# A change to a kernel

A Trainium2 kernel in Tile. Each change is traced through the code before it is run; then its result is given, and at the end why.

## The inputs

From the reference program:

~~~python
D_MODEL = 1024
BATCH = 1
SEQ = 256
DEPTH = 2
M_HEADS = 4
M_QK_DIM = 128
M_V_DIM = 256
M_QK_WIDTH = M_HEADS * M_QK_DIM
M_V_WIDTH = M_HEADS * M_V_DIM
M_CHUNK = 64
CONV_K = 4
A_Q_HEADS = 16
A_KV_HEADS = 4
A_HEAD_DIM = 64
A_GROUP = A_Q_HEADS // A_KV_HEADS
A_Q_WIDTH = A_Q_HEADS * A_HEAD_DIM
A_KV_WIDTH = A_KV_HEADS * A_HEAD_DIM
WINDOW = 128
N_BUCKETS = 32
MAX_DISTANCE = 128
D_FF = 4 * D_MODEL
EPS = 1e-6
IN_SIZES = (2 * M_QK_WIDTH, M_V_WIDTH, M_V_WIDTH, M_HEADS, M_HEADS,
            A_Q_WIDTH, A_KV_WIDTH, A_KV_WIDTH, D_MODEL, D_MODEL)
N_IN = sum(IN_SIZES)
kernel_name = "hybrid_mlstm_swa_sink_t5bias_sqrelu"
_drawn_inputs = setup_inputs
def setup_inputs(seed: int = 0) -> dict:
    key = jax.random.key(seed)
    ks = jax.random.split(key, 20)
    f32 = jnp.float32
    nrm = lambda k, shape, s: jax.random.normal(k, shape, f32) * s
    return {
        "x": nrm(ks[0], (BATCH, SEQ, D_MODEL), 1.0),
        "norm_mix_g": 1.0 + nrm(ks[1], (DEPTH, D_MODEL), 0.05),
        "w_in": nrm(ks[2], (DEPTH, D_MODEL, N_IN), D_MODEL ** -0.5),
        "conv_w": nrm(ks[3], (DEPTH, CONV_K, 2 * M_QK_WIDTH), CONV_K ** -0.5),
        "conv_b": nrm(ks[4], (DEPTH, 2 * M_QK_WIDTH), 0.02),
        "b_igate": nrm(ks[5], (DEPTH, M_HEADS), 0.1),
        "b_fgate": jnp.linspace(3.0, 6.0, M_HEADS, dtype=f32)[None] + nrm(ks[6], (DEPTH, M_HEADS), 0.1),
        "mlstm_norm_g": 1.0 + nrm(ks[7], (DEPTH, M_V_WIDTH), 0.05),
        "attn_sinks": nrm(ks[8], (DEPTH, A_Q_HEADS), 0.5),
        "rel_bias": nrm(ks[9], (N_BUCKETS, A_Q_HEADS), 0.5),
        "w_branch_m": nrm(ks[10], (DEPTH, M_V_WIDTH, D_MODEL), M_V_WIDTH ** -0.5),
        "w_branch_a": nrm(ks[11], (DEPTH, A_Q_WIDTH, D_MODEL), A_Q_WIDTH ** -0.5),
        "w_out": nrm(ks[12], (DEPTH, D_MODEL, D_MODEL), D_MODEL ** -0.5),
        "norm_mlp_g": 1.0 + nrm(ks[13], (DEPTH, D_MODEL), 0.05),
        "w_up": nrm(ks[14], (DEPTH, D_MODEL, D_FF), D_MODEL ** -0.5),
        "w_down": nrm(ks[15], (DEPTH, D_FF, D_MODEL), D_FF ** -0.5),
        "final_norm_g": 1.0 + nrm(ks[16], (D_MODEL,), 0.05),
    }
def setup_inputs(seed=0):
    import zlib
    import numpy as np
    out = dict(_drawn_inputs(seed))
    spreads = {}
    factors = {'conv_b': 8.0, 'b_igate': 64.0, 'mlstm_norm_g': 2.995, 'attn_sinks': 6.683}
    for name, (base, spread) in spreads.items():
        noise = np.random.default_rng([zlib.crc32(name.encode()), seed]).standard_normal(out[name].shape)
        drawn = base * np.exp(spread * noise) if base else spread * noise
        out[name] = __import__('jax').numpy.asarray(drawn.astype(out[name].dtype))
    for name, factor in factors.items():
        out[name] = (out[name] * factor).astype(out[name].dtype)
    return out
~~~

## The kernel

This version passes the check below.

~~~python
import math
from contextlib import ExitStack
import numpy as np
import concourse.bass as bass
import concourse.tile as tile
from concourse import mybir
from concourse._compat import with_exitstack
from concourse.masks import make_identity
F32 = mybir.dt.float32
F32R = mybir.dt.float32r
BF16 = mybir.dt.bfloat16
AF = mybir.ActivationFunctionType
ALU = mybir.AluOpType
P = 128
T = 256
D = 1024
KT = D // P
DEPTH = 2
EPS = 1e-6
N_IN = 6664
MV0, MO0, GATE0, AQ0, AK0, GA0, GB0 = 1024, 2048, 3072, 3080, 4104, 4616, 5640
NEG = -1.0e30
NB_BUCKETS = 32
MAXD = 128
D_FF = 4096
def t5_bucket(n):
    max_exact = NB_BUCKETS // 2
    n = np.maximum(n, 0)
    large = max_exact + (
        np.log(np.maximum(n, 1) / max_exact) / np.log(MAXD / max_exact) * (NB_BUCKETS - max_exact)
    ).astype(np.int32)
    large = np.minimum(large, NB_BUCKETS - 1)
    return np.where(n < max_exact, n, large).astype(np.int32)
@with_exitstack
def trunk(ctx: ExitStack, tc: tile.TileContext, x, norm_mix_g, w_in, conv_w, conv_b, b_igate, b_fgate,
          mlstm_norm_g, attn_sinks, rel_bias, w_branch_m, w_branch_a, w_out, norm_mlp_g, w_up, w_down,
          final_norm_g, out):
    nc = tc.nc
    const = ctx.enter_context(tc.tile_pool(name="const", bufs=1))
    wp = ctx.enter_context(tc.tile_pool(name="wp", bufs=1))
    act = ctx.enter_context(tc.tile_pool(name="act", bufs=1))
    ps = ctx.enter_context(tc.tile_pool(name="ps", bufs=1, space=bass.MemoryType.PSUM))
    dram = ctx.enter_context(tc.tile_pool(name="dram", bufs=1, space=bass.MemoryType.DRAM))
    E = mybir.EngineType
    ctx.enter_context(tc.manual_schedule(engines={E.PE, E.Activation, E.DVE, E.SP, E.Pool}))
    n_names = [0]
    def nm(s):
        n_names[0] += 1
        return f"{s}_{n_names[0]}"
    def psA():
        return ps.tile([P, 512], F32, tag="A", bufs=4, name=nm("pa"))
    def psB():
        return ps.tile([P, 512], F32, tag="B", bufs=4, name=nm("pb"))
    def tmp():
        return act.tile([P, 512], F32, tag="tmp", bufs=4, name=nm("tmp"))
    def small():
        return act.tile([P, 8], F32, tag="small", bufs=32, name=nm("sm"))
    def big8(shape=(P, 2, D), dtype=F32):
        return act.tile(list(shape), dtype, tag="big8", bufs=4, name=nm("b8"))
    def xT_tiles(tag):
        if tag == "big8":
            return big8((P, KT, T), F32R), big8((P, KT, T), F32R)
        return (act.tile([P, KT, T], F32R, tag=tag + "h", bufs=1, name=nm("xh")),
                act.tile([P, KT, T], F32R, tag=tag + "l", bufs=1, name=nm("xl")))
    N_RAW, N_SPL, AHEAD = 4, 7, 4
    pieces, pc, last_use, raws = [], {}, {}, {}
    n_dma, n_split = [0], [0]
    def piece(w, kt, c0):
        def load(raw):
            nc.sync.dma_start(raw[:, :1024], w[kt * P : (kt + 1) * P, c0 : c0 + 1024])
        pieces.append((load, 1024))
        return len(pieces) - 1
    def half_piece(w, k2, c0):
        def load(raw):
            nc.sync.dma_start(raw[:, :1024].rearrange("p (k c) -> p k c", k=2),
                              w[k2 * 256 : (k2 + 1) * 256, c0 : c0 + 512].rearrange("(k p) c -> p k c", p=P))
        pieces.append((load, 1024))
        return len(pieces) - 1
    def kv_piece(w, k2):
        def load(raw):
            rv = raw.rearrange("p (k c) -> p k c", k=2)
            wv = w[k2 * 256 : (k2 + 1) * 256, :].rearrange("(k p) c -> p k c", p=P)
            nc.sync.dma_start(rv[:, :, 0:512], wv[:, :, AK0 : AK0 + 512])
            nc.sync.dma_start(rv[:, :, 512:520], wv[:, :, GATE0 : GATE0 + 8])
        pieces.append((load, 1040))
        return len(pieces) - 1
    def pump_dma():
        j = n_dma[0]
        if j < len(pieces):
            raws[j] = wp.tile([P, 1040], F32, tag="raw", bufs=N_RAW, name=nm("raw"))
            pieces[j][0](raws[j])
            n_dma[0] += 1
    los = []
    def pump_lo():
        for j in los:
            raw, n = raws.pop(j), pieces[j][1]
            hi, lo = pc[j]
            nc.vector.tensor_tensor(lo[:, :n], raw[:, :n], hi[:, :n].bitcast(F32), op=ALU.subtract)
            pump_dma()
        los.clear()
    def pump_lo_part(a, b):
        for j in los:
            hi, lo = pc[j]
            nc.vector.tensor_tensor(lo[:, a:b], raws[j][:, a:b], hi[:, a:b].bitcast(F32), op=ALU.subtract)
    def pump_lo_done():
        for j in los:
            raws.pop(j)
            pump_dma()
        los.clear()
    def pump_hi(s, target):
        while n_split[0] <= min(target, len(pieces) - 1):
            j = n_split[0]
            if j >= N_SPL and last_use[j - N_SPL] >= s:
                return
            if j not in raws:
                return
            raw, n = raws[j], pieces[j][1]
            hi = wp.tile([P, 1040], F32R, tag="hi", bufs=N_SPL, name=nm("hi"))
            lo = wp.tile([P, 1040], F32R, tag="lo", bufs=N_SPL, name=nm("lo"))
            nc.scalar.copy(hi[:, :n], raw[:, :n])
            pc[j] = (hi, lo)
            los.append(j)
            n_split[0] += 1
    def pump_split(s, target):
        while True:
            n0 = n_split[0]
            pump_hi(s, target)
            pump_lo()
            if n_split[0] == n0:
                return
    slots = []
    side = {}
    def slot(units, post=()):
        slots.append((units, list(post)))
        i = len(slots) - 1
        for need, _ in units:
            for p_ in need:
                last_use[p_] = i
        return i
    late, limits, tails = {}, {}, {}
    def at(i, f):
        side.setdefault(i, []).append(f)
    last = {}
    def at_last(i, f):
        last.setdefault(i, []).append(f)
    def at_late(i, f):
        late.setdefault(i, []).append(f)
    def run_slots():
        for s, (units, post) in enumerate(slots):
            for f in side.get(s, ()):
                f()
            need = [p_ for n, _ in units for p_ in n]
            target = (max(need) if need else n_split[0] - 1 - AHEAD) + AHEAD
            target = min(target, limits.get(s, target))
            pump_hi(s, target)
            for f in late.get(s, ()):
                f()
            pump_lo()
            pump_split(s, target)
            for f in last.get(s, ()):
                f()
            for _, emit in units:
                emit()
            for f in post:
                f()
    def xs(st, key, xT, pid, kt, tt, hf, first, last, w0=0, n=512):
        def emit():
            xh, xl = st[xT]
            wh, wl = pc[pid]
            b = st[key][:, :n]
            s = slice(tt * P, (tt + 1) * P)
            c = slice(w0 + hf * 512, w0 + hf * 512 + n)
            nc.tensor.matmul(b, xh[:, kt, s], wh[:, c], start=first, stop=False)
            nc.tensor.matmul(b, xh[:, kt, s], wl[:, c], start=False, stop=False)
            nc.tensor.matmul(b, xl[:, kt, s], wh[:, c], start=False, stop=last)
        return ([pid], emit)
    def ws(st, key, half, xT, pid, kt, wc, first, last):
        def emit():
            xh, xl = st[xT]
            wh, wl = pc[pid]
            o = st[key][:, half * T : (half + 1) * T]
            c = slice(wc, wc + P)
            nc.tensor.matmul(o, wh[:, c], xh[:, kt, :], start=first and half == 0, stop=False, skip_group_check=True)
            nc.tensor.matmul(o, wh[:, c], xl[:, kt, :], start=False, stop=False, skip_group_check=True)
            nc.tensor.matmul(o, wl[:, c], xh[:, kt, :], start=False, stop=last, skip_group_check=True)
        return ([pid], emit)
    def call(f):
        return ([], f)
    def xs_group(st, bkey, xT, w, c0, head="k", tail="k", k0=0, first=True, last=True, alloc=True):
        pid = [piece(w, k0 + k, c0) for k in range(8)]
        start = len(slots)
        tails[start] = tail
        def u(k, tt, hf):
            return xs(st, (bkey, tt, hf), xT, pid[k], k, tt, hf, first and k == 0, last and k == 7)
        for g, order in ((0, head), (4, tail)):
            ks = range(g, g + 4)
            if order == "k":
                sl = [[u(k, tt, hf) for tt in (0, 1) for hf in (0, 1)] for k in ks]
            elif order == "t":
                sl = [[u(k, tt, hf) for k in kk for hf in (0, 1)] for tt in (0, 1) for kk in (ks[:2], ks[2:])]
            elif order == "th":
                sl = [[u(k, tt, hf) for k in ks] for tt in (0, 1) for hf in (0, 1)]
            elif order == "ht":
                sl = [[u(k, tt, hf) for k in ks] for hf in (0, 1) for tt in (0, 1)]
            for x_ in sl:
                slot(x_)
        if alloc:
            at(start, lambda: st.update({(bkey, tt, hf): psA() for tt in (0, 1) for hf in (0, 1)}))
        return start
    def ws_slot(st, bkey, xT, w, kt, c0, alloc=psA):
        pid = piece(w, kt, c0)
        i = slot([ws(st, (bkey, m // 2), m % 2, xT, pid, kt, m * P, kt == 0, kt == KT - 1) for m in range(8)])
        if kt == 0:
            at(i, lambda: st.update({(bkey, m): alloc() for m in range(4)}))
        return i
    def ws_group(st, bkey, xT, w, c0, tail="b", head="k"):
        start = len(slots)
        tails[start] = tail
        pid = [piece(w, kt, c0) for kt in range(KT)]
        def u(k, b, hf):
            return ws(st, (bkey, b), hf, xT, pid[k], k, (2 * b + hf) * P, k == 0, k == KT - 1)
        for g, order in ((0, head), (4, tail)):
            ks = range(g, g + 4)
            if order == "k":
                for k in ks:
                    slot([u(k, b, hf) for b in range(4) for hf in range(2)])
            elif order == "p":
                for kk in (ks[:2], ks[2:]):
                    for bb in ((0, 1), (2, 3)):
                        slot([u(k, b, hf) for b in bb for k in kk for hf in range(2)])
            else:
                for b in range(4):
                    slot([u(k, b, hf) for k in ks for hf in range(2)])
        at(start, lambda: st.update({(bkey, b): psA() for b in range(4)}))
        return start
    def after(i, f):
        slots[i][1].append(f)
    def by_bank(s, f):
        for i, (tt, hf) in enumerate(((0, 0), (0, 1), (1, 0), (1, 1))):
            after(s + 4 + i if tails[s] != "k" else s + 7, lambda tt=tt, hf=hf: f(tt, hf))
    def by_ws_bank(s, f):
        for b in range(4):
            after(s + 4 + b if tails[s] != "k" else s + 7, lambda b=b: f(b))
    def evac_split(pt, hi, lo, scale=None):
        if scale is None:
            nc.scalar.copy(hi, pt)
            nc.vector.tensor_tensor(lo, pt, hi.bitcast(F32), op=ALU.subtract)
        else:
            nc.scalar.activation(hi, pt, AF.Copy, scale=scale)
            nc.vector.scalar_tensor_tensor(lo, pt, scale, hi.bitcast(F32), op0=ALU.mult, op1=ALU.subtract)
    def transpose_half(src, xT, tt, hf, scale=None):
        pt = psB()
        for j in range(4):
            nc.tensor.transpose(pt[:, j * P : (j + 1) * P], src[:, j * P : (j + 1) * P], ident)
        s = (slice(None), slice(4 * hf, 4 * hf + 4), slice(tt * P, (tt + 1) * P))
        evac_split(pt.rearrange("p (k t) -> p k t", k=4), xT[0][s], xT[1][s], scale)
    def hc(hf):
        return slice(hf * 512, (hf + 1) * 512)
    class Norm:
        def __init__(self, tt):
            self.tt = tt
            self.ss = small()
            self.xn = {}
        def square(self, hf, eng="act"):
            j = tmp()
            xs_ = X[:, self.tt, hc(hf)]
            a = self.ss[:, hf : hf + 1]
            if eng == "act":
                nc.scalar.activation(j, xs_, AF.Square, scale=1.0 / 32, accum_out=a)
            else:
                nc.vector.tensor_tensor_reduce(j, xs_, xs_, 1.0 / D, 0.0, op0=ALU.mult, op1=ALU.add, accum_out=a)
        def rstd(self):
            ms, self.r = small(), small()
            nc.vector.tensor_scalar(ms[:, :1], self.ss[:, 0:1], EPS, self.ss[:, 1:2], op0=ALU.add, op1=ALU.add)
            nc.gpsimd.tensor_tensor(self.r[:, :1], ms[:, :1], mhalf[:, :1], op=ALU.pow)
        def scale(self, hf, g):
            self.xn[hf] = tmp()
            nc.vector.scalar_tensor_tensor(self.xn[hf], X[:, self.tt, hc(hf)], self.r[:, :1], g(hf), op0=ALU.mult,
                                           op1=ALU.mult)
        def tr(self, hf, xT):
            transpose_half(self.xn[hf], xT, self.tt, hf)
    X = const.tile([P, 2, D], F32, name="X")
    xv = x[0].rearrange("(t p) d -> p t d", p=P)
    gtiles = {}
    def load_g(key, src):
        t = act.tile([P, D], F32, tag="g", bufs=1, name=nm("g"))
        nc.gpsimd.dma_start(t, src.partition_broadcast(P))
        gtiles[key] = t
    def g_of(key):
        return lambda hf: gtiles[key][:, hc(hf)]
    ident = const.tile([P, P], F32, name="ident")
    identb = const.tile([P, P], BF16, name="identb")
    mhalf = const.tile([P, 1], F32, name="mhalf")
    ones = const.tile([P, 1], F32, name="ones")
    mask = const.tile([P, P], BF16, name="mask")
    sel = const.tile([P, 4], F32R, name="sel")
    Rs = const.tile([P, 384], F32R, name="Rs")
    cw = const.tile([P, 80], F32, name="cw")
    gb_bias = const.tile([P, 2, 8], F32, name="gb_bias")
    sink = const.tile([P, 2, 16], F32, name="sink")
    nsink = const.tile([P, 2, 16], F32, name="nsink")
    biasT = const.tile([P, 16, T], F32, name="biasT")
    vm = const.tile([P, 2, 4, 257], F32, name="vm")
    S0 = {}
    N_WARM = (26, 16, 8)
    def small_loads():
        S0["b8"] = big8()
        rows = S0["rows"] = S0["b8"][:80, 0, 0:P]
        rb = S0["rb"] = const.tile([NB_BUCKETS, 16], F32, name="rb")
        nc.sync.dma_start(rb, rel_bias)
        for l in range(DEPTH):
            nc.sync.dma_start(gb_bias[:, l, 0:4], b_igate[l].partition_broadcast(P))
            nc.sync.dma_start(gb_bias[:, l, 4:8], b_fgate[l].partition_broadcast(P))
            nc.sync.dma_start(sink[:, l, :], attn_sinks[l].partition_broadcast(P))
            nc.sync.dma_start(rows[40 * l : 40 * l + 32, :], conv_w[l].rearrange("j (m c) -> (j m) c", c=P))
            nc.sync.dma_start(rows[40 * l + 32 : 40 * l + 40, :], conv_b[l].rearrange("(m c) -> m c", c=P))
    def setup_start():
        grow = big8()[:8, 0, 0:P]
        nc.sync.dma_start(X[:, 0, 0:512], xv[:, 0, 0:512])
        nc.sync.dma_start(X[:, 0, 512:], xv[:, 0, 512:])
        nc.sync.dma_start(grow, norm_mix_g[0].rearrange("(k c) -> k c", c=P))
        for i in range(N_RAW):
            if i == 3:
                nc.sync.dma_start(X[:, 1, :], xv[:, 1, :])
            pump_dma()
        small_loads()
        nc.vector.memset(mhalf, -0.5)
        nc.vector.memset(ones, 1.0)
        j = small()
        nc.scalar.activation(j[:, 0:1], mhalf, AF.Exp)
        make_identity(nc, ident)
        nc.vector.memset(mask, 0.0)
        pw = psA()
        for _ in range(N_WARM[0]):
            nc.tensor.matmul(pw[:, :P], mask, mask, start=True, stop=True)
        pg = psA()
        nc.tensor.transpose(pg[:, :8], grow, ident[:8, :8])
        S0["gcol"] = const.tile([P, KT], F32, name="gcol")
        S0["pg"], S0["pw"] = pg, pw
        for _ in range(N_WARM[1]):
            nc.tensor.matmul(pw[:, :P], mask, mask, start=True, stop=True)
    def setup_small():
        nc.vector.tensor_copy(identb, ident)
        nc.gpsimd.affine_select(
            out=mask, in_=mask, pattern=[[1, P]], compare_op=ALU.is_ge, fill=NEG, base=0, channel_multiplier=-1)
        nc.gpsimd.memset(vm[:, :, :, 256:257], 1.0)
        z = tmp()
        nc.gpsimd.memset(z, 0.0)
        nc.scalar.copy(Rs, z[:, 0:384])
        for r in (0, 32):
            nc.gpsimd.affine_select(out=z[r : r + 32, 0:4], in_=z[r : r + 32, 0:4], pattern=[[-1, 4]],
                                    compare_op=ALU.not_equal, fill=1.0, base=0, channel_multiplier=1)
        nc.scalar.copy(sel, z[:, 0:4])
    def setup_cols():
        pt = psB()
        nc.tensor.transpose(pt[:, :80], S0["rows"], ident[:80, :80])
        nc.vector.tensor_copy(cw, pt[:, :80])
        pt = psB()
        nc.tensor.transpose(pt[:16, :NB_BUCKETS], S0["rb"], ident[:NB_BUCKETS, :NB_BUCKETS])
        nc.vector.tensor_scalar(nsink, sink, -1.0, None, op0=ALU.mult)
        rbT = const.tile([16, NB_BUCKETS], F32, name="rbT")
        nc.vector.tensor_scalar(rbT, pt[:16, :NB_BUCKETS], -1.0, None, op0=ALU.mult)
        Et = S0["b8"][:16, 1, 0:384]
        nc.gpsimd.memset(Et, -NEG)
        bk = t5_bucket(np.arange(P))
        nc.gpsimd.tensor_copy(Et[:, 127 : 127 + 16], rbT[:, 0:16])
        for b in range(16, NB_BUCKETS):
            idx = np.nonzero(bk == b)[0]
            if len(idx):
                lo, n = int(idx[0]), len(idx)
                nc.gpsimd.tensor_copy(Et[:, 127 + lo : 127 + lo + n], rbT[:, b : b + 1].to_broadcast([16, n]))
        ed = dram.tile([16, 384], F32, name="ed")
        nc.gpsimd.dma_start(ed, Et)
        S0["ed"], S0["tz"] = ed, [big8((P, 8, T)) for _ in range(2)]
    def load_bias(q):
        ed, tz = S0["ed"], S0["tz"][q // 2][:, q % 2 * 4 : q % 2 * 4 + 4, :]
        nc.sync.dma_start(tz, bass.AP(ed.tensor, ed.offset + q * 4 * 384, [[1, P], [384, 4], [1, T]]))
    def setup_bias(q):
        tz = S0["tz"][q // 2]
        rev = bass.AP(tz.tensor, tz.offset + (q % 2) * 4 * T + T - 1, [list(tz.ap[0]), [T, 4], [-1, T]])
        nc.scalar.copy(biasT[:, 4 * q : 4 * q + 4, :], rev)
    def boundary(st_prev, bkey, prev, st, xkey, nxt, gkey, xtag):
        def add(tt, hf):
            nc.vector.tensor_tensor(X[:, tt, hc(hf)], X[:, tt, hc(hf)], st_prev[(bkey, tt, hf)], op=ALU.add)
        N = {}
        def s0():
            N[0] = Norm(0)
            add(0, 0)
            N[0].square(0)
        def s1():
            add(0, 1)
            N[0].square(1)
            N[0].rstd()
            N[0].scale(0, g_of(gkey))
            N[0].scale(1, g_of(gkey))
        def s2():
            N[1] = Norm(1)
            add(1, 0)
        after(prev, s0)
        after(prev + 1, s1)
        after(prev + 2, s2)
        def mid(hf):
            if hf == 0:
                st[xkey] = xT_tiles(xtag)
            N[0].tr(hf, st[xkey])
        slots[prev + 3][0].insert(2, call(lambda: mid(0)))
        slots[prev + 3][0].insert(4, call(lambda: mid(1)))
        k3 = slots[nxt + 1][0][-1][0][0]
        def s3():
            add(1, 1)
            N[1].square(0)
            pump_hi(nxt, k3)
            N[1].square(1)
            pump_lo_part(0, 512)
            N[1].rstd()
            pump_lo_part(512, 1024)
            pump_lo_done()
            N[1].scale(0, g_of(gkey))
            N[1].scale(1, g_of(gkey))
        after(prev + 3, s3)
        limits[nxt] = limits[nxt + 1] = k3
        slots[nxt + 1][0].insert(2, call(lambda: N[1].tr(0, st[xkey])))
        slots[nxt + 1][0].insert(4, call(lambda: N[1].tr(1, st[xkey])))
    def first_norm(st, xtag, nxt):
        xh, xl = st["hT"] = xT_tiles(xtag)
        N = [Norm(0), Norm(1)]
        gcol, xn, pts = S0["gcol"], {}, {}
        def scale(tt, hf):
            xn[tt, hf] = tmp()
            nc.vector.tensor_scalar(xn[tt, hf], X[:, tt, hc(hf)], N[tt].r[:, :1], None, op0=ALU.mult)
        def tr(tt, hf):
            pts[tt, hf] = psB()
            for j in range(4):
                nc.tensor.transpose(pts[tt, hf][:, j * P : (j + 1) * P], xn[tt, hf][:, j * P : (j + 1) * P], ident)
        def hi(tt, ks):
            for k in ks:
                nc.scalar.activation(xh[:, k, tt * P : (tt + 1) * P], pts[tt, k // 4][:, k % 4 * P : (k % 4 + 1) * P],
                                     AF.Copy, scale=gcol[:, k : k + 1])
        def lo(tt, ks):
            for k in ks:
                s = slice(tt * P, (tt + 1) * P)
                nc.vector.scalar_tensor_tensor(xl[:, k, s], pts[tt, k // 4][:, k % 4 * P : (k % 4 + 1) * P],
                                               gcol[:, k : k + 1], xh[:, k, s].bitcast(F32), op0=ALU.mult,
                                               op1=ALU.subtract)
        N[0].square(0)
        N[0].square(1, "dve")
        N[0].rstd()
        nc.scalar.copy(gcol, S0["pg"][:, :8])
        pump_hi(0, 0)
        scale(0, 0)
        tr(0, 0)
        for _ in range(N_WARM[2]):
            nc.tensor.matmul(S0["pw"][:, :P], mask, mask, start=True, stop=True)
        pump_lo_part(0, 512)
        hi(0, (0, 1))
        lo(0, (0, 1))
        pump_lo_part(512, 1024)
        pump_lo_done()
        pump_hi(0, 1)
        hi(0, (2, 3))
        pump_lo()
        lo(0, (2, 3))
        pump_hi(0, 2)
        N[1].square(0)
        N[1].square(1)
        pump_lo()
        N[1].rstd()
        scale(0, 1)
        pump_hi(0, 3)
        scale(1, 0)
        pump_lo()
        scale(1, 1)
        def tr_all(tt, hf):
            tr(tt, hf)
            hi(tt, range(4 * hf, 4 * hf + 4))
            lo(tt, range(4 * hf, 4 * hf + 4))
        for i in range(4):
            limits[nxt + i] = 3 + max(0, i - 1)
        slots[nxt + 1][0].insert(2, call(lambda: tr_all(1, 0)))
        slots[nxt + 2][0].insert(1, call(lambda: tr_all(0, 1)))
        slots[nxt + 2][0].insert(4, call(lambda: tr_all(1, 1)))
    def mixer(l, ta, tb):
        w = w_in[l]
        st = {}
        s_mv = xs_group(st, "mv", "hT", w, MV0, head="t")
        def mv_evac(tt, hf):
            o = vm[:, tt, 2 * hf : 2 * hf + 2, 0:256]
            i = st[("mv", tt, hf)].rearrange("p (h c) -> p h c", h=2)
            if hf:
                nc.vector.tensor_copy(o, i)
            else:
                nc.scalar.copy(o, i)
        by_bank(s_mv, mv_evac)
        s_kv = len(slots)
        for k2 in range(4):
            pid = kv_piece(w, k2)
            units = []
            for kk in range(2):
                kt, w0 = 2 * k2 + kk, kk * 520
                f, e = kt == 0, kt == 7
                units += [ws(st, "kk", m, "hT", pid, kt, w0 + m * P, f, e) for m in range(2)]
                units += [xs(st, ("kv", tt), "hT", pid, kt, tt, 0, f, e, w0=w0 + 256, n=264) for tt in range(2)]
            slot(units)
        at(s_kv, lambda: st.update({("kv", 0): psA(), ("kv", 1): psA(), "kk": psA()}))
        def kv_evac():
            va = st["va"] = act.tile([P, 2, 256], F32, tag="va", bufs=1, name=nm("va"))
            gt = st["gt"] = act.tile([P, 2, 8], F32, tag="gt", bufs=1, name=nm("gt"))
            st["kraw"] = tmp()
            nc.scalar.copy(st["kraw"], st["kk"])
            for tt in range(2):
                nc.vector.tensor_tensor(gt[:, tt, :], st[("kv", tt)][:, 256:264], gb_bias[:, l, :], op=ALU.add)
                nc.vector.tensor_copy(va[:, tt, :], st[("kv", tt)][:, 0:256])
        after(s_kv + 3, kv_evac)
        def k_split():
            kh = st["kh"] = act.tile([P, 4, T], F32R, tag="kh", bufs=1, name=nm("kh"))
            kl = st["kl"] = act.tile([P, 4, T], F32R, tag="kl", bufs=1, name=nm("kl"))
            kr = st["kraw"].rearrange("p (a t) -> p a t", a=2)
            for par in range(2):
                src = kr[par * 64 : par * 64 + 64]
                own, oth = slice(par * 64, par * 64 + 64), slice(64 - par * 64, 128 - par * 64)
                khv, klv = (t[:, 2 * par : 2 * par + 2, :] for t in (kh, kl))
                for d in (own, oth):
                    nc.scalar.copy(khv[d], src)
                    nc.gpsimd.tensor_tensor(klv[d], src, khv[own].bitcast(F32), op=ALU.subtract)
        s_aq = ws_group(st, "aq", "hT", w, AQ0)
        def aq_evac(i):
            if i % 2 == 0:
                st[("q", i // 2)] = big8((P, 8, T), F32R)
            t = st[("q", i // 2)].rearrange("p (b a) t -> p b a t", b=2)
            bi = st[("aq", i)].rearrange("p (m t) -> p m t", m=2)
            h0 = 2 * (i % 2)
            for par in range(2):
                r = slice(par * 64, par * 64 + 64)
                nc.scalar.activation(t[r, par, h0 : h0 + 2, :], bi[r], AF.Copy, scale=-0.125)
            for par in range(2):
                r, o = slice(par * 64, par * 64 + 64), slice(64 - par * 64, 128 - par * 64)
                nc.vector.scalar_tensor_tensor(t[o, par, h0 : h0 + 2, :], bi[r], -0.125,
                                               t[r, par, h0 : h0 + 2, :].bitcast(F32), op0=ALU.mult,
                                               op1=ALU.subtract)
        for i in range(4):
            after(s_aq + (4 + i if tails[s_aq] != "k" else 7), lambda i=i: aq_evac(i))
        at(s_aq + 1, k_split)
        def s24():
            return act.tile([P, 2, 4], F32, tag="small", bufs=32, name=nm("sm"))
        def gates1():
            gt = st["gt"]
            f = gt[:, :, 4:8]
            e, z, z2, q, mn, a1, a2, a3 = (s24() for _ in range(8))
            g = nc.gpsimd
            nc.vector.scalar_tensor_tensor(a1, f, -1.0, f, op0=ALU.mult, op1=ALU.min)
            nc.scalar.activation(e, a1, AF.Exp)
            nc.vector.tensor_scalar(mn, f, 0.0, None, op0=ALU.min)
            g.tensor_scalar(a2, e, 2.0, None, op0=ALU.add)
            nc.vector.reciprocal(a3, a2)
            g.tensor_tensor(z, e, a3, op=ALU.mult)
            g.tensor_tensor(z2, z, z, op=ALU.mult)
            g.tensor_scalar(q, z2, 1.0 / 15, 1.0 / 13, op0=ALU.mult, op1=ALU.add)
            for k in (11, 9, 7, 5, 3, 1):
                qm, qn = s24(), s24()
                g.tensor_tensor(qm, q, z2, op=ALU.mult)
                g.tensor_scalar(qn, qm, 1.0 / k, None, op0=ALU.add)
                q = qn
            qm, qn = s24(), s24()
            g.tensor_tensor(qm, q, z, op=ALU.mult)
            g.tensor_scalar(qn, qm, -2.0, None, op0=ALU.mult)
            lf = st["lf"] = act.tile([P, 2, 4], F32, tag="lf", bufs=1, name=nm("lf"))
            g.tensor_tensor(lf, qn, mn, op=ALU.add)
        def gates2():
            pg = psB()
            for tt in range(2):
                nc.tensor.transpose(pg[:4, tt * P : (tt + 1) * P], st["lf"][:, tt, :], ident)
                nc.tensor.transpose(pg[:4, T + tt * P : T + (tt + 1) * P], st["gt"][:, tt, 0:4], ident)
            G = big8((P, 4, 512))
            LT, R = G[:4, 0, :], G[:4, 3, 0:384]
            nc.vector.tensor_copy(LT, pg[:4, :])
            B, A, M, NMr = G[:4, 1, 0:T], G[:4, 1, T:], G[:4, 2, 0:T], G[:4, 2, T:]
            st["gv"] = (R, B, A, M, NMr)
            for tt in range(2):
                s = slice(tt * P, (tt + 1) * P)
                nc.vector.tensor_tensor_scan(B[:, s], ones[:4, :].to_broadcast([4, P]), LT[:, s], 0.0, op0=ALU.mult, op1=ALU.add)
            nc.vector.tensor_tensor(A, LT[:, T:], B, op=ALU.subtract)
        def gates2b():
            R, B, A, M, NMr = st["gv"]
            m1 = act.tile([4, 1], F32, tag="m1", bufs=1, name=nm("m1"))
            nc.vector.tensor_tensor_scan(M[:, 0:P], A[:, 0:P], A[:, 0:P], 0.0, op0=ALU.max, op1=ALU.max)
            nc.vector.tensor_tensor(m1, B[:, P - 1 : P], M[:, P - 1 : P], op=ALU.add)
            nc.vector.tensor_tensor_scan(M[:, P:T], A[:, P:T], A[:, P:T], m1, op0=ALU.max, op1=ALU.max)
        def gates2c():
            R, B, A, M, NMr = st["gv"]
            nc.vector.tensor_scalar(R[:, 0:P], M[:, 0:P], -1.0, None, op0=ALU.mult)
            nc.vector.tensor_scalar(R[:, P : 2 * P], M[:, P:T], -1.0, B[:, P - 1 : P], op0=ALU.mult, op1=ALU.add)
            nc.vector.tensor_scalar(R[:, 2 * P :], M[:, P:T], -1.0, None, op0=ALU.mult)
            nc.vector.scalar_tensor_tensor(NMr, B, -1.0, M, op0=ALU.mult, op1=ALU.subtract)
            nc.scalar.copy(Rs[0:4, :], R)
            nc.vector.tensor_tensor(Rs[32:36, :], R, Rs[0:4, :].bitcast(F32), op=ALU.subtract)
            st["A"], st["NMr"] = A, NMr
        def gates3():
            pc_ = psB()
            for tt in range(2):
                s = slice(tt * P, (tt + 1) * P)
                nc.tensor.transpose(pc_[:, tt * 8 : tt * 8 + 4], st["A"][:, s], ident[:4, :4])
                nc.tensor.transpose(pc_[:, tt * 8 + 4 : tt * 8 + 8], st["NMr"][:, s], ident[:4, :4])
            cols = st["cols"] = act.tile([P, 2, 8], F32, tag="cols", bufs=1, name=nm("cols"))
            guard = st["guard"] = act.tile([P, 2, 4], F32, tag="guard", bufs=1, name=nm("guard"))
            pcv = pc_[:, :16].rearrange("p (t c) -> p t c", t=2)
            nc.vector.tensor_copy(cols, pcv)
            nc.scalar.activation(guard, pcv[:, :, 4:8], AF.Exp)
        at_late(s_aq + 1, gates1)
        at_last(s_aq + 8, gates2)
        at_last(s_aq + 9, gates2b)
        at_last(s_aq + 10, gates2c)
        at(s_aq + 14, gates3)
        s_qk = ws_group(st, "qk", "hT", w, 0, tail="k", head="p")
        def cwc(j, m):
            return cw[:, 40 * l + j * 8 + m : 40 * l + j * 8 + m + 1]
        def qk_evac(i):
            if i == 0:
                st["raw"] = big8((P, 8, T))
                st["qkT"] = big8((P, 8, T))
            b = st[("qk", i)].rearrange("p (m t) -> p m t", m=2)
            o = st["raw"][:, 2 * i : 2 * i + 2, :]
            if i % 2:
                nc.vector.tensor_copy(o, b)
            else:
                nc.scalar.copy(o, b)
        for i in range(4):
            after(s_qk + (4 + i if tails[s_qk] != "k" else 7), lambda i=i: qk_evac(i))
        def conv(m):
            raw, y = st["raw"], st["qkT"]
            for s in (1, 2, 3):
                nc.vector.scalar_tensor_tensor(y[:, m, s:], raw[:, m, : T - s], cwc(3 - s, m), y[:, m, s:],
                                               op0=ALU.mult, op1=ALU.add)
        def conv0(m):
            raw, y = st["raw"], st["qkT"]
            nc.scalar.activation(y[:, m, :], raw[:, m, :], AF.Identity, bias=cwc(4, m), scale=cwc(3, m))
        def silu(i):
            y = st["qkT"][:, 2 * i : 2 * i + 2, :]
            th = tmp().rearrange("p (m t) -> p m t", m=2)
            nc.scalar.activation(th, y, AF.Tanh, scale=0.5)
            nc.vector.scalar_tensor_tensor(y, th, 1.0, y, op0=ALU.add, op1=ALU.mult)
        s_mo = xs_group(st, "mo", "hT", w, MO0, tail="th")
        for m in range(8):
            at_last(s_mo + 2 * m, lambda m=m: conv0(m))
            at_late(s_mo + 2 * m + 1, lambda m=m: conv(m))
        s_gb = None
        def mo_evac(tt, hf):
            if (tt, hf) == (0, 0):
                st["mo_t"] = big8()
            nc.scalar.activation(st["mo_t"][:, tt, hc(hf)], st[("mo", tt, hf)], AF.Tanh, scale=0.5)
        by_bank(s_mo, mo_evac)
        def mo_g(tt, hf):
            o = st["mo_t"][:, tt, hc(hf)]
            nc.vector.scalar_tensor_tensor(o, o, 1.0, gtiles["gm"][:, hc(hf)], op0=ALU.add, op1=ALU.mult)
        def gate(key, c0):
            s = ws_group(st, key, "hT", w, c0, tail="k")
            def evac(b):
                if b == 0:
                    st[key + "_t"] = big8((P, 4, 512))
                nc.scalar.activation(st[key + "_t"][:, b, :], st[(key, b)], AF.Tanh, scale=0.5)
            by_ws_bank(s, evac)
            return s
        s_gb = gate("gb", GB0)
        s_ga = gate("ga", GA0)
        for i in range(4):
            at_late(s_mo + 4 * i + 6, lambda i=i: silu(i))
            at_last(s_gb + i, lambda i=i: mo_g(i // 2, i % 2))
        s_ba = ws_group(st, "ba", "haT", w_branch_a[l], 0)
        def ba_evac(b):
            if b == 0:
                st["y"] = big8((P, 4, 512))
            nc.vector.scalar_tensor_tensor(st["y"][:, b, :], st["gb_t"][:, b, :], 1.0, st[("ba", b)],
                                           op0=ALU.add, op1=ALU.mult)
        by_ws_bank(s_ba, ba_evac)
        def att1(h):
            g = h // 4
            q, kh, kl = st[("q", h // 8)][:, h % 2 * 4 + h % 8 // 2, :], st["kh"], st["kl"]
            gk = g % 2 * 2 + g // 2
            sp = psB()
            nc.tensor.matmul(sp[:, 0:P], q[:, 0:P], kh[:, gk, 0:P], start=True, stop=False, skip_group_check=True)
            nc.tensor.matmul(sp[:, 0:P], q[:, 0:P], kl[:, gk, 0:P], start=False, stop=True, skip_group_check=True)
            nc.tensor.matmul(sp[:, P : 3 * P], q[:, P:T], kh[:, gk, :], start=False, stop=False, skip_group_check=True)
            nc.tensor.matmul(sp[:, P : 3 * P], q[:, P:T], kl[:, gk, :], start=False, stop=True, skip_group_check=True)
            L = act.tile([P, 384], F32, tag="L", bufs=4, name=nm("L"))
            nmx, sm = small(), small()
            sk, nsk = sink[:, l, h : h + 1], nsink[:, l, h : h + 1]
            nc.vector.tensor_tensor_reduce(L[:, 0:P], sp[:, 0:P], biasT[:, h, P:T], 1.0, nsk, op0=ALU.add,
                                           op1=ALU.min, accum_out=nmx[:, 0:1])
            nc.vector.tensor_tensor_reduce(L[:, P:384], sp[:, P:384], biasT[:, h, :], 1.0, nsk, op0=ALU.add,
                                           op1=ALU.min, accum_out=nmx[:, 1:2])
            nc.scalar.activation(L[:, 0:P], L[:, 0:P], AF.Exp, scale=-1.0, bias=nmx[:, 0:1], accum_out=sm[:, 0:1])
            nc.scalar.activation(L[:, P:384], L[:, P:384], AF.Exp, scale=-1.0, bias=nmx[:, 1:2], accum_out=sm[:, 1:2])
            nc.scalar.activation(sm[:, 2:4], nmx[:, 0:2], AF.Exp, bias=sk)
            st[("att", h)] = (L, sm)
        def att2(h):
            L, sm = st[("att", h)]
            dn = small()
            nc.vector.tensor_tensor(dn[:, 0:2], sm[:, 0:2], sm[:, 2:4], op=ALU.add)
            nc.vector.reciprocal(dn[:, 2:4], dn[:, 0:2])
            nc.gpsimd.tensor_scalar(L[:, 0:P], L[:, 0:P], dn[:, 2:3], None, op0=ALU.mult)
            nc.gpsimd.tensor_scalar(L[:, P:384], L[:, P:384], dn[:, 3:4], None, op0=ALU.mult)
        def att3(h):
            L, _ = st[("att", h)]
            tp = psB()
            for j in range(3):
                nc.tensor.transpose(tp[:, j * P : (j + 1) * P], L[:, j * P : (j + 1) * P], ident)
            PT = act.tile([P, 384], F32, tag="PT", bufs=4, name=nm("PT"))
            if h in (0, 14):
                nc.vector.tensor_copy(PT, tp[:, 0:384])
            else:
                nc.scalar.copy(PT, tp[:, 0:384])
            st[("att", h)] = PT
        def att4(h0):
            g = h0 // 4
            if h0 == 0:
                st["haT"] = xT_tiles(tb)
            st["pv"] = psB()
            pv, va, haT = st["pv"], st["va"], st["haT"]
            vs = slice(g * 64, (g + 1) * 64)
            for h in range(h0, h0 + 4):
                c = slice((h % 4 // 2) * T, (h % 4 // 2 + 1) * T)
                hs = slice((h % 2) * 64, (h % 2) * 64 + 64)
                o, PT = pv[hs, c], st[("att", h)]
                nc.tensor.matmul(o, va[:, 0, vs], PT[:, 0:T], start=(h < h0 + 2), stop=False, skip_group_check=True)
                nc.tensor.matmul(o[:, P:T], va[:, 1, vs], PT[:, T:384], start=False, stop=True, skip_group_check=True)
            evac_split(pv.rearrange("p (m t) -> p m t", m=2), haT[0][:, 2 * g : 2 * g + 2, :],
                       haT[1][:, 2 * g : 2 * g + 2, :])
        heads_at = (2, 3, 3, 4, 5, 6, 6, 7, 8, 9, 10, 12, 14, 20, 20, 22)
        for h in range(16):
            at_late(s_qk + heads_at[h], lambda h=h: att1(h))
        steps = [(heads_at[h] + j, 4 - j, f, h) for h in range(16) for j, f in ((1, att2), (3, att3))]
        steps += [(heads_at[h + 3] + 4, 0, att4, h) for h in range(0, 16, 4)]
        for i, _, f, h in sorted(steps, key=lambda t: (t[0], t[1], t[3])):
            at(s_qk + i, lambda f=f, h=h: f(h))
        sc = 0.25 * 128.0 ** -0.5
        def mem1(h):
            cols, qk = st["cols"], st["qkT"]
            pw = psB()
            nc.tensor.matmul(pw[:, :384], sel[:, h : h + 1].to_broadcast([P, P]), Rs, start=True, stop=False,
                             skip_group_check=True)
            nc.tensor.matmul(pw[:, 0:P], identb, mask, start=False, stop=False, skip_group_check=True)
            nc.tensor.matmul(pw[:, T:384], identb, mask, start=False, stop=True, skip_group_check=True)
            W = act.tile([P, 384], F32, tag="L", bufs=4, name=nm("W"))
            nc.scalar.activation(W[:, 0:T], pw[:, 0:T], AF.Exp, bias=cols[:, 0, h : h + 1])
            nc.scalar.activation(W[:, T:384], pw[:, T:384], AF.Exp, bias=cols[:, 1, h : h + 1])
            sp = psB()
            nc.tensor.matmul(sp[:, 0:T], qk[:, 4 + h, 0:P], qk[:, h, :], start=True, stop=True,
                             skip_group_check=True)
            nc.tensor.matmul(sp[:, T:384], qk[:, 4 + h, P:T], qk[:, h, P:T], start=False, stop=True,
                             skip_group_check=True)
            nc.vector.scalar_tensor_tensor(W, sp[:, :384], sc, W, op0=ALU.mult, op1=ALU.mult)
            st[("W", h)] = W
        def mem2(h):
            W, guard, mo = st[("W", h)], st["guard"], st["mo_t"]
            pns = []
            for tt in range(2):
                pn = psB()
                nc.tensor.matmul(pn[:, :257], W[:, tt * P : (tt + 1) * P], vm[:, 0, h, :], start=True, stop=(tt == 0))
                if tt:
                    nc.tensor.matmul(pn[:, :257], W[:, T:384], vm[:, 1, h, :], start=False, stop=True)
                pns.append(pn)
            rr, s2, rs = small(), small(), small()
            for tt in range(2):
                pn, dd = pns[tt], small()
                nc.vector.tensor_scalar(dd[:, 1:2], pn[:, 256:257], -1.0, guard[:, tt, h : h + 1], op0=ALU.mult,
                                        op1=ALU.max)
                nc.vector.tensor_scalar(dd[:, 0:1], pn[:, 256:257], dd[:, 1:2], None, op0=ALU.max)
                nc.vector.reciprocal(rr[:, tt : tt + 1], dd[:, 0:1])
                j = tmp()
                nc.scalar.activation(j[:, :256], pn[:, :256], AF.Square, scale=rr[:, tt : tt + 1],
                                     accum_out=s2[:, tt : tt + 1])
            nc.vector.tensor_scalar(s2[:, 2:4], s2[:, 0:2], 4.0 / 256, 4.0 * EPS, op0=ALU.mult, op1=ALU.add)
            nc.gpsimd.tensor_tensor(rs[:, 0:2], s2[:, 2:4], mhalf.to_broadcast([P, 2]), op=ALU.pow)
            st[("mem", h)] = (pns, rr, rs)
        def mem3(h):
            pns, rr, rs = st[("mem", h)]
            mo = st["mo_t"]
            nc.vector.tensor_tensor(rs[:, 2:4], rs[:, 0:2], rr[:, 0:2], op=ALU.mult)
            for tt in range(2):
                o = mo[:, tt, h * 256 : (h + 1) * 256]
                nc.vector.scalar_tensor_tensor(o, pns[tt][:, :256], rs[:, 2 + tt : 3 + tt], o, op0=ALU.mult,
                                               op1=ALU.mult)
        for h in range(4):
            at(s_ga + 2 * h + 1, lambda h=h: mem1(h))
            at_late(s_ga + 2 * h + 2, lambda h=h: mem2(h))
            at(s_ga + 2 * h + 4, lambda h=h: mem3(h))
        def hm_tr(tt, hf):
            if (tt, hf) == (0, 0):
                st["hmT"] = xT_tiles(ta)
            transpose_half(st["mo_t"][:, tt, hc(hf)], st["hmT"], tt, hf)
        for i in range(4):
            at(s_ba + (1, 3, 4, 5)[i], lambda i=i: hm_tr(i // 2, i % 2))
        s_bm = ws_group(st, "bm", "hmT", w_branch_m[l], 0)
        def y_part(b):
            if b == 0:
                st["yT"] = xT_tiles(tb)
            t, yy = tmp(), st["y"][:, b, :]
            nc.vector.scalar_tensor_tensor(t, st["ga_t"][:, b, :], 1.0, st[("bm", b)], op0=ALU.add, op1=ALU.mult)
            nc.vector.tensor_tensor(yy, yy, t, op=ALU.add)
            evac_split(yy.rearrange("p (m t) -> p m t", m=2), st["yT"][0][:, 2 * b : 2 * b + 2, :],
                       st["yT"][1][:, 2 * b : 2 * b + 2, :], scale=0.5)
        by_ws_bank(s_bm, y_part)
        s_wo = xs_group(st, "wo", "yT", w_out[l], 0, tail="th")
        at(s_kv, lambda: load_g("gm", mlstm_norm_g[l]))
        at_late(s_ga + 3, lambda: load_g("mlp", norm_mlp_g[l]))
        return st, s_mv, s_wo
    def mlp(l, ta, tb):
        st = {}
        NCH = D_FF // D
        s_u0 = len(slots)
        pid = [half_piece(w_up[l], k2, 0) for k2 in range(4)]
        for tt in range(2):
            for kk in (0, 2):
                slot([xs(st, ("u0", tt), "h2", pid[k2], 2 * k2 + j, tt, j, k2 + j == 0, k2 + j == 4)
                      for k2 in (kk, kk + 1) for j in range(2)])
        pid = [half_piece(w_up[l], k2, 512) for k2 in range(4)]
        for k2 in range(4):
            slot([ws(st, ("u0b", b // 2), b % 2, "h2", pid[k2], 2 * k2 + j, j * 512 + b * P, k2 + j == 0, k2 + j == 4)
                  for j in range(2) for b in range(4)])
        at(s_u0, lambda: st.update({("u0", 0): psA(), ("u0", 1): psA(), ("u0b", 0): psA(), ("u0b", 1): psA()}))
        us = {}
        def relu_sq(src):
            r = tmp()
            nc.scalar.activation(r, src, AF.Relu)
            nc.vector.scalar_tensor_tensor(r, src, 0.0, r, op0=ALU.max, op1=ALU.mult)
            return r
        def u0_tok(tt):
            st[("u0s", tt)] = relu_sq(st[("u0", tt)])
        def u0_ch():
            sq = [relu_sq(st[("u0b", b)]) for b in range(2)]
            for b in range(2):
                s = (slice(None), slice(4 + 2 * b, 6 + 2 * b), slice(None))
                evac_split(sq[b].rearrange("p (m t) -> p m t", m=2), *(x_[s] for x_ in st[("u", 0)]))
        def u0_tr(tt):
            if tt == 0:
                st[("u", 0)] = xT_tiles(tb)
            transpose_half(st[("u0s", tt)], st[("u", 0)], tt, 0)
        def u_evac(c):
            u = st[("u", c)] = xT_tiles(tb if c % 2 == 0 else "big8")
            sq = [relu_sq(st[(f"u{c}", i)]) for i in range(4)]
            for i in range(4):
                sv = sq[i].rearrange("p (m t) -> p m t", m=2)
                evac_split(sv, u[0][:, 2 * i : 2 * i + 2, :], u[1][:, 2 * i : 2 * i + 2, :])
        def U(j):
            c, kt = 1 + j // 8, j % 8
            i = ws_slot(st, f"u{c}", "h2", w_up[l], kt, c * D, alloc=psB)
            if kt == 7:
                after(i, lambda: u_evac(c))
            return i
        def Dn(j):
            c, kt = j // 8, j % 8
            pid = piece(w_down[l], j, 0)
            ends = l + 1 == DEPTH and j == 27
            return slot([xs(st, ("d", tt, hf), ("u", c), pid, kt, tt, hf, j == 0, ends and tt == 1 and hf == 1)
                         for tt in (0, 1) for hf in (0, 1)])
        for tt in range(2):
            after(s_u0 + 1 + 2 * tt, lambda tt=tt: u0_tok(tt))
            at_late(s_u0 + 5 + tt, lambda tt=tt: u0_tr(tt))
        after(s_u0 + 7, u0_ch)
        for j in range(4):
            U(j)
        for j in range(28):
            i = Dn(j)
            if j == 0:
                at(i, lambda: st.update({("d", tt, hf): psA() for tt in (0, 1) for hf in (0, 1)}))
            if j < 20:
                U(4 + j)
        pid = [piece(w_down[l], 28 + k, 0) for k in range(4)]
        s_t = len(slots)
        for tt in (0, 1):
            for hf in (0, 1):
                if l + 1 == DEPTH and tt and hf:
                    at(len(slots), lambda: st.update({("e", e): psB() for e in range(2)}))
                    for e in range(2):
                        slot([xs(st, ("e", e), ("u", 3), pid[k], 4 + k, tt, hf, k == 0, k == 3, w0=256 * e, n=256)
                              for k in range(4)])
                else:
                    slot([xs(st, ("d", tt, hf), ("u", 3), pid[k], 4 + k, tt, hf, False, k == 3) for k in range(4)])
        if l + 1 < DEPTH:
            at(s_t - 12, lambda: load_g("mix", norm_mix_g[l + 1]))
        else:
            at(s_t - 12, lambda: load_g("fin", final_norm_g))
        return st, s_u0, s_t
    prev = None
    firsts = []
    for l in range(DEPTH):
        ta, tb = "xa", "xb"
        stm, s_mv, s_wo = mixer(l, ta, tb)
        if prev is None:
            firsts = (stm, ta, s_mv)
        else:
            boundary(prev[0], "d", prev[1], stm, "hT", s_mv, "mix", ta)
        stp, s_u0, s_t = mlp(l, ta, tb)
        boundary(stm, "wo", s_wo + 4, stp, "h2", s_u0, "mlp", ta)
        prev = (stp, s_t)
        if l == 0:
            at(s_mv + 2, setup_small)
            at(s_mv + 4, setup_cols)
            for q in range(4):
                at(s_mv + 12 + q, lambda q=q: load_bias(q))
                at(s_mv + 18 + q, lambda q=q: setup_bias(q))
    stp, s_t = prev
    ov = out[0].rearrange("(t p) d -> p t d", p=P)
    def fin0(hf):
        xx = X[:, 0, hc(hf)]
        nc.vector.tensor_tensor(xx, xx, stp[("d", 0, hf)], op=ALU.add)
        if hf == 0:
            S0["fn"] = Norm(0)
        n = S0["fn"]
        n.square(hf)
        if hf:
            for h2 in (0, 1):
                xx = X[:, 0, hc(h2)]
                nc.vector.tensor_tensor(xx, xx, gtiles["fin"][:, hc(h2)], op=ALU.mult)
                if h2 == 0:
                    n.rstd()
            o = tmp()
            nc.scalar.activation(o, X[:, 0, hc(0)], AF.Copy, scale=n.r[:, :1])
            nc.scalar.dma_start(ov[:, 0, hc(0)], o)
            o = tmp()
            nc.vector.tensor_scalar(o, X[:, 0, hc(1)], n.r[:, :1], None, op0=ALU.mult)
            nc.sync.dma_start(ov[:, 0, hc(1)], o)
    def fin1(part):
        a, b = ((0, 512), (512, 768), (768, 1024))[part]
        xx, d = X[:, 1, a:b], stp[("e", part - 1) if part else ("d", 1, 0)]
        if part == 0:
            S0["ss"] = small()
            nc.vector.tensor_tensor(X[:, 1, 512:], X[:, 1, 512:], stp[("d", 1, 1)], op=ALU.add)
        ss = S0["ss"]
        nc.vector.tensor_tensor(xx, xx, d[:, : b - a], op=ALU.add)
        j = tmp()
        nc.scalar.activation(j[:, : b - a], xx, AF.Square, scale=1.0 / 32, accum_out=ss[:, part : part + 1])
        if part == 1:
            nc.vector.tensor_scalar(ss[:, 3:4], ss[:, 0:1], EPS, ss[:, 1:2], op0=ALU.add, op1=ALU.add)
        if part < 2:
            nc.vector.tensor_tensor(xx, xx, gtiles["fin"][:, a:b], op=ALU.mult)
            return
        ms, r = small(), small()
        nc.vector.tensor_tensor(ms[:, :1], ss[:, 2:3], ss[:, 3:4], op=ALU.add)
        nc.gpsimd.tensor_tensor(r[:, :1], ms[:, :1], mhalf[:, :1], op=ALU.pow)
        o = tmp()
        nc.scalar.activation(o[:, :384], X[:, 1, 0:384], AF.Copy, scale=r[:, :1])
        nc.scalar.dma_start(ov[:, 1, 0:384], o[:, :384])
        o = big8()[:, 0, :]
        nc.vector.scalar_tensor_tensor(o[:, 768:1024], xx, r[:, :1], gtiles["fin"][:, a:b], op0=ALU.mult, op1=ALU.mult)
        nc.vector.tensor_scalar(o[:, 384:768], X[:, 1, 384:768], r[:, :1], None, op0=ALU.mult)
        nc.sync.dma_start(ov[:, 1, 384:1024], o[:, 384:1024])
    for hf in range(2):
        after(s_t + hf, lambda hf=hf: fin0(hf))
    for part in range(3):
        after(s_t + 2 + part, lambda part=part: fin1(part))
    setup_start()
    first_norm(*firsts)
    run_slots()
_INS = ["x", "norm_mix_g", "w_in", "conv_w", "conv_b", "b_igate", "b_fgate", "mlstm_norm_g", "attn_sinks",
        "rel_bias", "w_branch_m", "w_branch_a", "w_out", "norm_mlp_g", "w_up", "w_down", "final_norm_g"]
def kernel(**inputs):
    import concourse.bacc as bacc
    from concourse.bass_utils import run_bass_kernel_spmd
    nc = bacc.Bacc("TRN2", target_bir_lowering=False, num_devices=1)
    arrays, args = {}, []
    for name in _INS:
        a = np.ascontiguousarray(inputs[name])
        arrays[f"in_{name}"] = a
        args.append(nc.dram_tensor(f"in_{name}", a.shape, mybir.dt.from_np(a.dtype), kind="ExternalInput").ap())
    args.append(nc.dram_tensor("out_0", (1, T, D), F32, kind="ExternalOutput").ap())
    with tile.TileContext(nc) as tc:
        trunk(tc, *args)
    r = run_bass_kernel_spmd(nc, [arrays], core_ids=[0])
    return r.results[0]["out_0"]
~~~

## The check

Each version is built for the chip and then run in the instruction-level simulator with its race detector on. The run must end, and the outputs must be finite and agree with the reference within bounds. A version can fail by a data race, a semaphore race, a deadlock, NaN or inf, wrong values, a read of memory that it has not written, or a refusal by the build. The simulator fills memory that was never written with NaN and refuses most reads of bytes that still belong to an earlier tile. Tile gives a tile its slot at its first write; tiles of one tag take their slots in the order in which the code first writes them, while other ready work may be reordered; a deadlock over slots is found when the kernel is built. The race detector takes semaphore waits and drains, with what follows from them, as order. Queue order serves between TensorE's matmuls and transposes, except in the row-tile case below; on another engine it does not order a compute instruction's write after an earlier compute instruction's read, whatever the distance. It also counts as data races, when nothing orders them, two engines on one PSUM bank and 32-partition quadrant, reads included; two matmuls from different row tiles of one tiling mode into one bank and quadrant; and two Pool instructions in which different Q7 cores both read or both write the same 16 partitions, the cores being counted from each operand's start partition. A wait on an engine's compute instruction covers its earlier compute instructions. Most reads of SBUF or PSUM bytes last written under another tensor's name are refused, padding included.

## Change 1, to the kernel above

~~~diff
--- before.py
+++ after.py
@@ -539,7 +539,6 @@
                                                op1=ALU.subtract)
         for i in range(4):
             after(s_aq + (4 + i if tails[s_aq] != "k" else 7), lambda i=i: aq_evac(i))
-        at(s_aq + 1, k_split)
         def s24():
             return act.tile([P, 2, 4], F32, tag="small", bufs=32, name=nm("sm"))
         def gates1():
@@ -606,10 +605,11 @@
             nc.vector.tensor_copy(cols, pcv)
             nc.scalar.activation(guard, pcv[:, :, 4:8], AF.Exp)
         at_late(s_aq + 1, gates1)
-        at_last(s_aq + 8, gates2)
-        at_last(s_aq + 9, gates2b)
-        at_last(s_aq + 10, gates2c)
-        at(s_aq + 14, gates3)
+        at_late(s_aq + 1, k_split)
+        at_last(s_aq + 6, gates2)
+        at_last(s_aq + 7, gates2b)
+        at_last(s_aq + 8, gates2c)
+        at(s_aq + 10, gates3)
         s_qk = ws_group(st, "qk", "hT", w, 0, tail="k", head="p")
         def cwc(j, m):
             return cw[:, 40 * l + j * 8 + m : 40 * l + j * 8 + m + 1]
@@ -724,7 +724,7 @@
                 nc.tensor.matmul(o[:, P:T], va[:, 1, vs], PT[:, T:384], start=False, stop=True, skip_group_check=True)
             evac_split(pv.rearrange("p (m t) -> p m t", m=2), haT[0][:, 2 * g : 2 * g + 2, :],
                        haT[1][:, 2 * g : 2 * g + 2, :])
-        heads_at = (2, 3, 3, 4, 5, 6, 6, 7, 8, 9, 10, 12, 14, 20, 20, 22)
+        heads_at = (0, 1, 2, 3, 4, 5, 6, 7, 8, 9, 10, 12, 14, 20, 20, 22)
         for h in range(16):
             at_late(s_qk + heads_at[h], lambda h=h: att1(h))
         steps = [(heads_at[h] + j, 4 - j, f, h) for h in range(16) for j, f in ((1, att2), (3, att3))]
~~~

### Trace

1. The hunks in order:
   - Hunk 1 drops `at(s_aq + 1, k_split)`. It concerns kh/kl (one slot each) and `kraw`, which is a `tmp` tile.
   - Hunk 2 adds `at_late(s_aq + 1, k_split)` behind gates1. It moves gates2 from s_aq+8 to s_aq+6, gates2b from 9 to 7, gates2c from 10 to 8, and gates3 from +14 to +10. This touches G (`big8`, bufs=4), psB, `m1`, Rs, cols and guard.
   - Hunk 3 moves heads 0, 1 and 2 from 2, 3, 3 to 0, 1, 2, and heads 4 to 6 stay within one slot of before (5→5 at index 4 becomes 4, then 5 and 6). It touches L and PT (bufs=4), psB and `small`.

   Correction on indices: the old list is 2,3,3,4,5,6,6,7 and the new one 0,1,2,3,4,5,6,7. Heads 3, 4 and 5 therefore each move one earlier, and heads 6 onward are unchanged.

2. Slot numbers. `mv` has 8 slots and kv has 4, so s_kv = s_mv+8 and s_aq = s_mv+12. `ws_group` gives 8 slots, so s_qk = s_aq+8. The tail of `aq` is the default "b", so `after(s_aq + (4 + i ...))` puts aq_evac(0..3) at the ends of slots s_aq+4..7. Within a slot `run_slots` emits side, pump_hi, late, lo and split, last, units, post.

3. k_split. Does it still precede the first reader of kh/kl? It runs late in s_aq+1. The first att1 is late in s_qk+0 = s_aq+8. `kraw` comes from kv_evac at s_kv+3 = s_aq-1, and no later `tmp()` is taken between that and slot s_aq+1. gates1 takes only `small` and lf. The order holds.

4. gates2 at s_aq+6. Its inputs `lf` and `gt` are written by gates1 at s_aq+1 and by kv_evac, both earlier. The data is there. The remaining question is the slot for `G = big8((P, 4, 512))`: which big8 tiles are live in layer 0 at that point?
   - `grow` is last read by the transpose in setup_start. `b8` is last read in setup_cols at s_mv+4 (rows, then `dma_start(ed, Et)`). Both can be released.
   - tz[0] is first written by load_bias(0) at s_mv+12 = s_aq+0. It holds q=0 and q=1, and is last read by setup_bias(1) at s_mv+19 = s_aq+7.
   - tz[1] is first written by load_bias(2) at s_aq+2 and last read by setup_bias(3) at s_aq+9.
   - q0 is first written by aq_evac(0) at the end of s_aq+4. It is read by att1 of heads 0 to 7, from s_aq+8 on.

   Three slots are live, and G takes the fourth at its `tensor_copy(LT, pg[:4, :])`.

5. Still in slot s_aq+6, after gates2, the post runs aq_evac(2): `if i % 2 == 0: st[("q", i // 2)] = big8((P, 8, T), F32R)`. Its first write is `nc.scalar.activation(t[r, par, ...], bi[r], AF.Copy, scale=-0.125)`. Which of the four can free a slot?
   - tz[0] needs setup_bias(1), `nc.scalar.copy(biasT..., rev)`, emitted at the start of s_aq+7. That is a later instruction on the same Activation queue.
   - tz[1] needs setup_bias(3) at s_aq+9, also Activation and later.
   - q0 needs att1(7) at s_qk+7.
   - G needs gates2b, gates2c and gates3 at s_aq+7, +8 and +10. gates2c includes `nc.scalar.copy(Rs[0:4, :], R)`, later on Activation too.

   All four releases stand behind the waiting activation.

6. Could setup_bias(1) be moved ahead of it? `tc.manual_schedule(engines={E.PE, E.Activation, E.DVE, E.SP, E.Pool})` names Activation, so its order is taken to be the code's. The Trainium skill states ScalarE's queue is strict FIFO, so the chip itself does not reorder either.

7. The old placement as a check on the count: q1 at the end of s_aq+6 made four (tz0, tz1, q0, q1). setup_bias(1) at s_aq+7 then freed tz0, and G took it at s_aq+8. The count fits exactly four and explains the old +8. In layer 1 no tz exists, so the cycle belongs to layer 0.

8. Remaining places.
   - gates3 at +10 follows gates2c at last of +8, so A and NMr are written.
   - PT: att3(0..3) land at s_qk+3..6, and att4(0) at s_qk+7 sorts before att3(4) at s_qk+7 by key 0 against 1. Four slots suffice.
   - L: att1(4) is late in s_qk+4, after att3(0) at s_qk+3.
   - biasT for heads 0 to 3 is written at s_aq+6, before s_aq+8. Heads 4 to 7 (s_aq+7) precede att1(4) at s_aq+12.

   These close.

9. Forecast: the certain fault is the big8 cycle. q1's first write on Activation waits for a slot that only later Activation work can release, and the build should find this as a deadlock. The only doubt is whether manual scheduling lets the builder hoist setup_bias(1).

Verdict before the run: it deadlocks (chance of passing: 5 in 100).

### Result

The version deadlocked.

~~~text
DeadlockException: Deadlock detected!
Tile raw_163_974 (needed by I-975, InstDMACopy from kernel.py::70) is waiting for a slot of tag 'raw' of pool 'wp' (bufs=4); all of that tag's slots are held by raw_134_772, raw_141_808, raw_142_811, raw_143_814.
Tile b8_147_908 (needed by I-909, InstActivation from kernel.py::534) is waiting for a slot of tag 'big8' of pool 'act' (bufs=4); all of that tag's slots are held by b8_144_840, b8_146_879, b8_55_389, b8_56_390.
Tile pa_151_948 (needed by I-1031, InstMatmult from kernel.py::183) is waiting for a slot of tag 'A' of pool 'ps' (bufs=4); all of that tag's slots are held by pa_149_946, pa_150_947, pa_96_616, pa_97_617.
If the tiles on a line above must be live at the same time, raise bufs= for their tag or give some of them another tag.
  line 966, in kernel: with tile.TileContext(nc) as tc:
~~~

## Trying a fix

Step 5 found it: b8_147_908 is its q1, and holders b8_144_840, b8_146_879, b8_55_389 and b8_56_390 are q0, G, tz[0] and tz[1]. The `raw` and `A` lines likely follow from it. Setup_bias(1) must precede q1, which preserves the earlier gates.

~~~diff
--- before.py
+++ after.py
@@ -898,5 +898,5 @@
             for q in range(4):
                 at(s_mv + 12 + q, lambda q=q: load_bias(q))
-                at(s_mv + 18 + q, lambda q=q: setup_bias(q))
+                at(s_mv + 17 + q, lambda q=q: setup_bias(q))
     stp, s_t = prev
     ov = out[0].rearrange("(t p) d -> p t d", p=P)
~~~

Setup_bias(1) now stands at the start of s_aq+6, ahead of aq_evac(2) on Activation, so tz[0] is released and tz[1], q0, G and q1 make exactly four. All loads still precede their copies; setup_bias(0) follows load_bias(0) by five slots. The next `big8` pair comes after gates3 and att1(7). The remaining risk is a fault hidden behind the failed build, such as a PSUM or Pool ordering fault in the moved heads. Chance of passing: 88 in 100.

The patched version passed the check.

The pass confirms that copying the bias one slot earlier clears the `big8` deadlock, though the patched version was not run on a chip. It cures the fault by program order and keeps the earlier gates and heads. It gives up one slot of distance between each `load_bias` and its `setup_bias`. Another place is `at_last(s_aq + 7, gates2)`, which would give up one slot of the change. The moved heads were not tested alone.

## Why change 1 failed

The rule is the check's: a tile takes its slot at its first write, and tiles of one tag are first written in code order. A first write that finds every slot held therefore needs a holder whose last use does not itself wait for that write. Here each holder had a use still to come that stood behind q1's write, on the Activation queue or through work that depends on it.

Before the change, G was first written in the last stage of s_aq+8, after q1's first write at the end of s_aq+6 and after `setup_bias(1)` at s_aq+7. So q1 took the fourth slot, and G took the one that `setup_bias(1)` released.

On a chip. The build stops while the instructions are being ordered, so no program exists and nothing reaches a chip.

The trace in hindsight. Step 5 decided it, on the live set listed in step 4, and its counts hold. Step 7's claim that the count explains the old +8 goes too far: `at_last(s_aq + 7, gates2)` would also come after setup_bias(1) and fit four. Step 1's slip on the heads was corrected inside that step.

Step 6 rested on an assumption about `tc.manual_schedule`, whose behaviour is not printed. The failing build agrees with it: setup_bias(1) was not hoisted past the wait, which was step 9's one doubt. Step 8's closures do not bear on this cycle, and they agree with the patched version passing.

To carry over. When a tile of a shared tag is first written earlier, list the tag's live tiles at the new point and at the next first write. Where no slot is free, check that some holder's last use can be issued without waiting for that write: with every engine's order fixed by `tc.manual_schedule`, as here, it stands earlier in the code, or it is on another engine and does not depend on the write or on what is queued behind it.
